# A change to a kernel

A Trainium2 kernel in raw Bass. Each change is traced through the code before it is run; then its result is given, and at the end why.

## The inputs

From the reference program:

~~~python
D_MODEL = 1024
BATCH = 1
SEQ = 512
DEPTH = 2
CTX_LEN = 256
GRID_W = 64
HEAD_DIM = 64
A_HEADS = 8
A_KV_HEADS = 2
A_WINDOW = 128
A_BLOCK = 128
B_HEADS = 8
NA_ROWS = 8
NA_COLS = 16
C_CH = 512
C_KSIZE = 31
M_HEADS = 4
M_DIM = 128
M_CHUNK = 128
N_BRANCH = 4
BRANCH_W = 512
N_EXPERTS = 16
EXPERT_FF = 1024
CAPACITY_FACTOR = 2
ROPE_BASE = 10000.0
LN_EPS = 1e-6
NEG_INF = -1e30
PROJ_SIZES = (A_HEADS * HEAD_DIM, A_KV_HEADS * HEAD_DIM, A_KV_HEADS * HEAD_DIM,
              B_HEADS * HEAD_DIM, B_HEADS * HEAD_DIM, B_HEADS * HEAD_DIM,
              2 * C_CH,
              M_HEADS * M_DIM, M_HEADS * M_DIM, M_HEADS * M_DIM, M_HEADS * M_DIM, 4 * M_HEADS)
PROJ_W = sum(PROJ_SIZES)
kernel_name = 'hybrid_dit_parallel_mixers_ec_moe'
_drawn_inputs = setup_inputs
def setup_inputs(seed: int = 0) -> dict:
    key = jax.random.key(seed)
    ks = jax.random.split(key, 40)
    f32 = jnp.float32
    D = D_MODEL
    beta = (8.0 * DEPTH) ** -0.25
    nrm = lambda k, shape, s: jax.random.normal(k, shape, f32) * s
    f_bias = jnp.linspace(3.0, 6.0, M_HEADS, dtype=f32)[None, :]
    mlstm_gate_b = jnp.concatenate([nrm(ks[10], (DEPTH, M_HEADS), 0.1), f_bias + nrm(ks[11], (DEPTH, M_HEADS), 0.1),
                                    nrm(ks[12], (DEPTH, M_HEADS), 0.1), f_bias + nrm(ks[13], (DEPTH, M_HEADS), 0.1)], axis=-1)
    return {
        'x': nrm(ks[0], (BATCH, SEQ, D), 1.0),
        'c': nrm(ks[1], (BATCH, D), 1.0),
        'ctx': nrm(ks[2], (BATCH, CTX_LEN, D), 1.0),
        'c_ctx': nrm(ks[3], (D,), 1.0),
        'w_mod': nrm(ks[4], (DEPTH, D, 6 * D), 0.5 * D ** -0.5),
        'b_mod': nrm(ks[5], (DEPTH, 6 * D), 0.02),
        'w_in': nrm(ks[6], (DEPTH, D, PROJ_W), D ** -0.5),
        'attn_sink': nrm(ks[7], (DEPTH, A_HEADS), 0.5),
        'na_rpb': nrm(ks[8], (DEPTH, B_HEADS, 2 * NA_ROWS - 1, 2 * NA_COLS - 1), 0.1),
        'conv_w': nrm(ks[9], (DEPTH, C_KSIZE, C_CH), C_KSIZE ** -0.5),
        'conv_b': nrm(ks[14], (DEPTH, C_CH), 0.02),
        'conv_ln_g': 1.0 + nrm(ks[15], (DEPTH, C_CH), 0.02),
        'conv_ln_b': nrm(ks[16], (DEPTH, C_CH), 0.02),
        'mlstm_gate_b': mlstm_gate_b,
        'w_branch': nrm(ks[17], (DEPTH, N_BRANCH, BRANCH_W, D), beta * BRANCH_W ** -0.5),
        'w_gate': nrm(ks[18], (DEPTH, D, N_BRANCH * D), D ** -0.5),
        'b_gate': nrm(ks[19], (DEPTH, N_BRANCH * D), 0.02),
        'w_out': nrm(ks[20], (DEPTH, D, D), beta * D ** -0.5),
        'ln1_g': 1.0 + nrm(ks[21], (DEPTH, D), 0.02),
        'ln1_b': nrm(ks[22], (DEPTH, D), 0.02),
        'w_router': nrm(ks[23], (DEPTH, D, N_EXPERTS), D ** -0.5),
        'w_exp_gate': nrm(ks[24], (DEPTH, N_EXPERTS, D, EXPERT_FF), D ** -0.5),
        'w_exp_up': nrm(ks[25], (DEPTH, N_EXPERTS, D, EXPERT_FF), D ** -0.5),
        'w_exp_down': nrm(ks[26], (DEPTH, N_EXPERTS, EXPERT_FF, D), beta * EXPERT_FF ** -0.5),
        'ln2_g': 1.0 + nrm(ks[27], (DEPTH, D), 0.02),
        'ln2_b': nrm(ks[28], (DEPTH, D), 0.02),
    }
def setup_inputs(seed=0):
    import zlib
    import numpy as np
    out = dict(_drawn_inputs(seed))
    spreads = {}
    factors = {'attn_sink': 64.0,
     'na_rpb': 64.0,
     'conv_b': 8.0,
     'conv_ln_g': 24.61,
     'conv_ln_b': 24.16,
     'b_gate': 8.0}
    for name, (base, spread) in spreads.items():
        noise = np.random.default_rng([zlib.crc32(name.encode()), seed]).standard_normal(out[name].shape)
        drawn = base * np.exp(spread * noise) if base else spread * noise
        out[name] = __import__('jax').numpy.asarray(drawn.astype(out[name].dtype))
    for name, factor in factors.items():
        out[name] = (out[name] * factor).astype(out[name].dtype)
    return out
~~~

## The kernel

This version passes the check below. Parts that the changes do not touch are left out, as marked.

~~~python
import concourse.bass as bass
from concourse import mybir
from contextlib import ExitStack, contextmanager
import numpy as np
P = 128
D = 1024
KD = D // P
DEPTH = 2
LAT, CTX = 512, 256
TOK = LAT + CTX
TL, TC = LAT // P, CTX // P
NT = TL + TC
# ... lines 13 to 21 left out
NBR = 4
# ... lines 23 to 51 left out
BRANCHES = (1, 2, 3, 0)
IN_ORDER = (10, 11, 12, 13, *range(10), *range(14, 22))
S_CONV, S_AB, S_D, S_O, S_MERGE = 0, 4, 14, 20, 22
# ... lines 55 to 62 left out
def scatters(j, b, per):
    if j == 0:
        return range(b - 1, b) if 1 <= b <= 2 * TL else range(0)
    c = 2 * TL + b // 2
    return range(c, c + 1) if b % 2 and c < per else range(0)
def scattered(c):
    return (c // TL, c % TL) if c < 2 * TL else ((c - 2 * TL) // TC, TL + (c - 2 * TL) % TC)
def ring_plan(l):
# ... lines 71 to 73 left out
    for q in range(IN_BLOCKS):
        if q in MOD_AB:
            plan += pair(*MOD_AB[q])
# ... lines 77 to 79 left out
    for it in range(2 * NBR):
        plan += [("gate", it, 0), ("gate", it, 1), ("branch", it)]
# ... lines 82 to 87 left out
MOD_AB = {5: (1, 0), 6: (1, 1), 7: (1, 2), 8: (1, 3), 9: (2, 0), 10: (2, 1), 11: (2, 2)}
# ... lines 89 to 93 left out
ORD = [{key: FIRST[l] + i for i, key in enumerate(PLAN[l])} for l in range(DEPTH)]
def split_block(l, q):
    return ORD[l]["in", q] if q < IN_BLOCKS else ORD[l]["gate", (q - IN_BLOCKS) // 2, (q - IN_BLOCKS) % 2]
LAYER_SIGNALS = """
mod_bias params_in mod_row mod_out x_in conv_zero rope_in bias_in0 bias_in1 a_moved a_scaled
a_max rows1_in router_in slots slots_out rows2_in acc_zero put_zero y_zero e_put e_val pair_in xg x2 x_out mod_cols modb_in mod_moved mod_stored modt_in mod_turned h_tmp h_hi h_done xhat_T
conv_glu rope_done rope_rot conv_sum conv_sq conv_sumsq a_exp a_scores a_probT a_turned a_out a_values m_cum
# ... lines 101 to 103 left out
p_var p_std z_gate r_cent r_exp e_sil q_var q_std conv_part ab_part d_part ab_out d_out
merge_part out_part ya_out ya_in yc_out yc_in conv_tapped x1_out x1_in pt_in0 pt_in1
""".split()
def tiles_out(l):
    return NT if l < DEPTH - 1 else TL
# ... lines 109 to 115 left out
def key_tiles(kind, n):
    lo, hi = local_keys(kind, n)
    return list(range(lo // P, hi // P)) + list(range(TL, NT))
def turn_groups(l):
    return [(u, b, min(2, len(key_tiles(kind, n)) - b)) for u, (kind, hh, n) in enumerate(head_pairs(l))
            for b in range(0, len(key_tiles(kind, n)), 2)]
def biased(l):
    return [u for u, (kind, hh, n) in enumerate(head_pairs(l)) if kind == "B" and n < TL]
def local_keys(kind, n):
    if n >= TL:
# ... lines 126 to 128 left out
    return max(n - 1, 0) * P, min(n + 2, TL) * P
class Chain:
    def __init__(self, eng, sem):
        self.eng, self.sem, self.n, self.at = eng, sem, 0, None
# ... lines 133 to 135 left out
    def wait(self, lag=0):
# ... lines 137 to 140 left out
        self.sem, self.before, self.now = sem, 0, 0
# ... lines 142 to 144 left out
    def at(self, v):
        return self.sem, v + self.before
    def next_layer(self):
        self.before, self.now = self.before + self.now, 0
# ... lines 149 to 167 left out
def build(nc, A, out):
# ... lines 169 to 173 left out
    with ctx:
# ... lines 175 to 180 left out
        def S(name, l=None):
            assert (name in LAYER_SIGNALS) == (l is not None), name
            return sems[name]
# ... lines 184 to 201 left out
        ps = ctx.enter_context(nc.psum_tensor("ps", [P, 8, 512], f32))
# ... lines 203 to 232 left out
        def mod_runs(g):
            runs = []
            for i, (layer, p) in enumerate(MOD_GROUPS[g]):
# ... lines 236 to 300 left out
        pick_l = [part[:, 0, g, :].rearrange("p (t e c) -> p t e c", t=TL, e=8) for g in range(2)]
# ... lines 302 to 332 left out
        AB_GROUPS = [(S_AB + b, j, 2, "f", "qA", 2 * b + j) for b in range(2) for j in range(2)]
        AB_GROUPS += [(S_AB + 2, j, 2, "f", "kA", j) for j in range(2)] + [(S_AB + 3, t, NT, "t", "vA", t) for t in range(NT)]
        AB_GROUPS += [(S_AB + 4 + b, j, 2, "f", "qB", 2 * b + j) for b in range(2) for j in range(2)]
        AB_GROUPS += [(S_AB + 6 + b, j, 2, "f", "kB", 2 * b + j) for b in range(2) for j in range(2)]
        AB_GROUPS += [(S_AB + 8 + b, t, NT, "t", "vB", (t, b)) for b in range(2) for t in range(NT)]
# ... lines 338 to 340 left out
        def group_parts(name, l, groups):
            return Parts(S(name, l), ring_used, [(ORD[l]["in", g[0]], g[1]) for g in groups],
                         {ORD[l]["in", g[0]]: g[2] for g in groups})
# ... lines 344 to 351 left out
        def gate_part(l, it, j):
            return ORD[l]["gate", it, j // 2], j % 2
# ... lines 354 to 356 left out
        class Split:
            def __init__(self, eng, which, tt=nc.gpsimd):
                self.eng, self.which, self.tt = eng, which, tt
            def mixers_from(self, l, q):
                self.eng.wait_ge(S("split_p"), l * MIX_SPLITS + q)
                state["split" + self.which, l] = q
            def mixers_to(self, l, end):
                key = "split" + self.which
                for q in range(state.get((key, l), 0), min(end, MIX_SPLITS)):
                    n = split_block(l, q)
                    if self.which == "hi":
                        self.eng.wait_ge(ring_in[n % RING], 16 * (n // RING + 1))
                        if q >= 2:
                            self.eng.wait_ge(ring_used, split_block(l, q - 2) + 1)
                        nc.scalar.activation(part[:, q % 2, 0, :], raw[:, n % RING, :], ACT.Copy).then_inc(S("split_h"), 1)
                    else:
                        self.eng.wait_ge(S("split_h"), l * (MIX_SPLITS + EXP_BLOCKS * E) + q + 1)
                        self.tt.tensor_tensor(part[:, q % 2, 1, :], raw[:, n % RING, :],
                                              part[:, q % 2, 0, :].bitcast(f32), ALU.subtract).then_inc(S("split_p"), 1)
                    state[key, l] = q + 1
# ... lines 377 to 380 left out
            def leave(self):
                self.eng.drain().then_inc(stage, 1)
                self.k += 1
                self.eng.wait_ge(stage, 4 * self.k)
        state = {}
        def layer(l):
            @block.sync
            def _(sp):
# ... lines 389 to 409 left out
                for key in PLAN[l]:
# ... lines 411 to 416 left out
                    else:
                        half, i = key[1] // NBR, BRANCHES[key[1] % NBR]
                        if key[0] == "gate":
# ... lines 420 to 436 left out
            def _(pool):
                st = state.setdefault("pool", Stages(pool))
                load = nc.gpsimd.dma_start
                split = Split(pool, "lo")
                def x_tile(l, t):
                    if l:
                        return x_d[t]
                    return A["x"][0, t * P:(t + 1) * P, :] if t < TL else A["ctx"][0, (t - TL) * P:(t - TL + 1) * P, :]
# ... lines 445 to 471 left out
                if l == 0:
                    for t in range(NT):
                        load(xall[:, t, :], x_tile(l, t)).then_inc(*S("x_in", l).by(16))
                if l == 0:
                    load(mod_bias[0:2, :], A["b_mod"][0:1, 0:MOD_FIRST * QC].to_broadcast([2, MOD_FIRST * QC])
                         ).then_inc(*S("mod_bias", l).by(16))
                if l:
                    pool.wait_ge(*S("mod_stored", l).at(0))
                    load_modt(l, 0, 4)
                load(conv_c[:, :, :], A["conv_c"][l]).then_inc(*S("params_in", l).by(16))
                load(gate_b[:, :], A["mlstm_gate_b"][l:l + 1, :].to_broadcast([P, 4 * MH])).then_inc(*S("params_in", l).by(16))
                load(sink_b[:, :], A["attn_sink"][l:l + 1, :].to_broadcast([P, HEADS])).then_inc(*S("params_in", l).by(16))
                load(mgate_b[:, :, :], A["b_gate"][l]).then_inc(*S("params_in", l).by(16))
                pool.wait_ge(*S("params_in", l).at(64))
                st.leave()
                if l == 0:
                    load_mod_bias(0)
# ... lines 489 to 496 stand in the diff
                    load_mod_bias(1)
                load(rope_t, A["rope"][:, 0:2 * LAT].rearrange("p (a n) -> p a n", a=2)).then_inc(*S("rope_in", l).by(16))
                load(rot, A["rope"][:, 2 * LAT:2 * LAT + P]).then_inc(*S("rope_in", l).by(16))
                pool.wait_ge(*S("rope_in", l).at(32))
                if l == 0:
                    store_mod(1)
                    load_mod_bias(2)
                    store_mod(2)
                pool.wait_ge(*S("conv_tapped", l).at(1))
                load(yc_d[:, :, 0:full * P], yc[:, :, 0:full * P]).then_inc(*S("yc_out", l).by(16))
                split.mixers_from(l, S_D)
                split.mixers_to(l, S_D + 1)
                pool.wait_ge(*S("yc_out", l).at(16))
                st.leave()
                withbias = biased(l)
                def load_bias(i):
                    _, hh, n = head_pairs(l)[withbias[i]]
# ... lines 514 to 516 left out
                for i in range(len(withbias)):
                    if i == 2:
                        split.mixers_to(l, S_D + 2)
# ... lines 520 to 527 left out
                split.mixers_to(l, S_O)
                if l == 0:
                    store_mod(3)
                split.mixers_to(l, S_O + 1)
# ... lines 532 to 535 left out
                split.mixers_to(l, S_O + 2)
                for i, (j, d, ch, outs) in enumerate(half_steps(l)):
# ... lines 538 to 545 left out
                split.mixers_to(l, S_MERGE + 1)
                st.leave()
                load(ys[:, 0:FB * TOK], ya_d).then_inc(*S("ya_in", l).by(16))
                if l == 0:
                    load_mod_bias(4)
                    for it, g in MOD_MERGE.items():
                        split.mixers_to(l, S_MERGE + 2 * it + 4)
# ... lines 553 to 555 left out
                split.mixers_to(l, MIX_SPLITS)
                st.leave()
                for v, src in enumerate((mod_d[l, 0:1, 2 * D:3 * D], mod_d[l, 1:2, 2 * D:3 * D],
# ... lines 559 to 575 left out
                for v, row in enumerate((slotR, affR)):
# ... lines 577 to 613 left out
                for v, src in enumerate((mod_d[l, 0:1, 5 * D:6 * D], mod_d[l, 1:2, 5 * D:6 * D],
# ... lines 615 to 627 left out
            def _(pe):
                st = state.setdefault("pe", Stages(pe))
                mm = nc.tensor.matmul
                n = FIRST[l]
                if l == 0:
                    pe.wait_ge(S("const_in"), 48)
                    pe.wait_ge(S("silu"), 1)
                taken = 0
                p0, v0, g0 = l * MIX_SPLITS, l * NV * E, l * NG * E
                def take(k=KD):
                    nonlocal n
                    pe.wait_ge(ring_in[n % RING], 16 * (n // RING + 1))
                    n += 1
                    return raw[:, (n - 1) % RING, :].rearrange("p (k n) -> p k n", k=k)
                def take_split():
                    nonlocal n, taken
                    pe.wait_ge(S("split_p"), p0 + taken + 1)
                    n, taken = n + 1, taken + 1
                    return [part[:, (taken - 1) % 2, v, :].rearrange("p (k n) -> p k n", k=KD) for v in range(2)]
                def passes(dst, pairs):
# ... lines 648 to 655 stand in the diff
                    return last
                def token_major(dst, w, c0, c1, t):
                    return passes(dst, [(h[:, k, t * P:(t + 1) * P], w[u][:, k, c0:c1]) for k in range(KD)
                                        for h, u in ((h_hi, 0), (h_hi, 1), (h_lo, 0))])
                full = tiles_out(l)
                even = [(0, TOK // 2, 0), (TOK // 2, TOK, 1)]
                some = even if full == NT else [(0, LAT, 0)]
                def mod_pair(g, i):
                    if g and i == 0:
                        pe.wait_ge(*S("mod_moved", 0).at(g))
                    ws = [take(), take()]
                    for k in range(KD):
                        for c in range(4):
                            last = mm(ps[32 * c:32 * c + 2, MOD_BANKS[g], i * P:(i + 1) * P], s2T[:, k, :],
                                      ws[c // 2][:, k, c % 2 * P:(c % 2 + 1) * P], start=k == 0, stop=k == KD - 1)
                            if k == KD - 1 and c % 2:
                                last.then_inc(ring_used, 1)
                def turn_modt(rows):
# ... lines 674 to 678 left out
                        w = take()
                        passes(psf[0:2, c * QC:(c + 1) * QC], [(s2T[:, k, :], w[:, k, :]) for k in range(KD)]).then_inc(ring_used, 1)
                    pe.wait_ge(*S("mod_row", l).at(MOD_FIRST // 2))
                    for v in range(2):
                        for k in range(KD):
                            o = (v * KD + k) * 2
                            last = nc.tensor.transpose(ps[:, 4, o:o + 2], mod_row[0:2, v * D + k * P:v * D + (k + 1) * P],
                                                       ident[0:2, 0:2])
                    last.then_inc(*S("mod_cols", l).by(1))
                else:
                    turn_modt(8 * KD)
                st.leave()
                for t in range(NT):
                    if t >= 2:
                        pe.wait_ge(*S("h_tmp", l).at(t - 1))
                    for k in range(KD):
                        last = nc.tensor.transpose(psf[:, t % 2 * D + k * P:t % 2 * D + (k + 1) * P],
                                                   xhat[:, t, k * P:(k + 1) * P], ident)
# ... lines 697 to 703 stand in the diff
                    for gate in range(2):
                        w = take_split()
# ... lines 706 to 714 stand in the diff
                        if g in between:
                            between[g]()
                        if b != block:
                            if b in ahead:
                                ahead[b]()
# ... lines 720 to 726 stand in the diff
                            last = token_major(ps[:, bank, 0:P + 4 * MH] if what == "vA" else ps[:, bank, 0:QC],
                                               w, 0, P + 4 * MH if what == "vA" else QC, j)
                        last.then_inc(*pa.by(ORD[l]["in", b], j))
                def rope(j):
                    if j == 0:
                        pe.wait_ge(*S("rope_in", l).at(32))
                        pe.wait_ge(*S("ab_out", l).at(6))
                    if j >= 1:
                        pe.wait_ge(*S("rope_done", l).at(j))
# ... lines 736 to 744 stand in the diff
                    u, b0, nb = gs[w]
                    kind, hh, t = us[u]
                    tiles = key_tiles(kind, t)
                    pe.wait_ge(*S("a_probT", l).at(w + 1))
                    if b0 == 0 and u >= 2:
                        pe.wait_ge(*S("a_out", l).at(u - 1))
                    for b in range(b0, b0 + nb):
                        for h2 in range(2):
                            c = hh // 2 * HD if kind == "A" else (2 * hh + h2) * HD
                            v = (vA if kind == "A" else vB)[:, tiles[b], c:c + HD]
                            last = mm(ps[h2 * HD:(h2 + 1) * HD, 6 + u % 2, 0:P], v,
                                      probT[:, w % NTURN, (2 * (b - b0) + h2) * P:(2 * (b - b0) + h2 + 1) * P],
                                      start=b == 0, stop=b == len(tiles) - 1)
                    last.then_inc(*S("a_values", l).by(1))
                for s in range(len(us) + TLAG):
                    if s < len(us):
                        kind, hh, t = us[s]
# ... lines 762 to 769 left out
                        if hi > lo:
                            for h2, (q, k) in enumerate(qk):
                                mm(ps[:, h2, 0:hi - lo], q, k[:, lo:hi], start=True, stop=True)
                        for h2, (q, k) in enumerate(qk):
# ... lines 774 to 792 left out
                def conv_sum():
                    pe.wait_ge(*S("yc_in", l).at(16))
                    for a, b, bk in cuts:
                        last = passes(ps[:, 6 + bk, 0:b - a], [(ones, y_v[2][:, j, a:b]) for j in range(FB)])
                    last.then_inc(*S("conv_sum", l).by(1))
                def conv_square(j):
# ... lines 799 to 801 left out
                    for a, b, bk in cuts:
                        last = mm(ps[:, 6 + bk, 0:b - a], ones, csq[:, j % 2, a:b], start=j == 0, stop=j == FB - 1)
                    last.then_inc(*S("conv_sumsq", l).by(1))
                project("d_part", D_GROUPS, S("d_out", l), 2,
                        {4: conv_sum, **{6 + 2 * j: lambda j=j: conv_square(j) for j in range(FB)}},
                        {} if l else {b: lambda at=at: mod_pair(*at) for b, at in MOD_D.items()})
                st.leave()
                for d, tri in enumerate((upper, lower)):
# ... lines 810 to 844 left out
                for i, (j, d, ch, outs) in enumerate(hs):
# ... lines 846 to 895 left out
                for it in range(2 * NBR):
# ... lines 897 to 900 left out
                    for j in range(FB):
# ... lines 902 to 905 left out
                        feature_major(4 * (g % 2), wg, j % 2 * P, some).then_inc(*pa.by(*gate_part(l, it, j)))
# ... lines 907 to 912 left out
                        for a, b, bk in some:
                            last = passes(ps[:, 4 * (g % 2) + 2 + bk, 0:b - a],
# ... lines 915 to 918 left out
                    if l == 0 and it in MOD_MERGE:
                        pe.wait_ge(*S("z_part", l).at(g - 1))
                        mod_pair(MOD_MERGE[it], 0)
# ... lines 922 to 924 left out
                for t in range(full + 2):
# ... lines 926 to 932 left out
                    if l == 0 and t >= full:
                        mod_pair(7, t - full)
# ... lines 935 to 953 left out
                if l == 0:
                    mod_pair(7, 2)
                    mod_pair(7, 3)
# ... lines 957 to 962 left out
                for k in range(KD):
                    for c in range(3 if full == NT else 2):
                        if g >= 4:
                            pe.wait_ge(*S("g_out", l).at(g - 3))
                        ts = range(TL) if c < 2 else range(TC)
                        passes(ps[:, g % 4, :],
                               [(x[:, t if c < 2 else TL + t, k * P:(k + 1) * P],
# ... lines 970 to 976 left out
                def scatter(c, bank, rows):
                    half, t = scattered(c)
                    at = slice(half * NCH, (half + 1) * NCH)
                    if t < TL:
                        last = passes(ps[:, bank, :], [(put[rows, t * P:(t + 1) * P], y[rows, at]) for y in (y_hi, y_lo)])
                    else:
                        last = mm(ps[:, bank, :], put_ctx[rows, (t - TL) * P:(t - TL + 1) * P], y_ctx[rows, at], start=True, stop=True)
# ... lines 984 to 990 left out
                with turns(pe, E // 2) as i:
                    for j in range(2):
                        pe.wait_ge(*S("xg", l).at(i * 4 + 2 * j + 2))
                        for b in range(EXP_BLOCKS):
# ... lines 995 to 1000 left out
                            if b < 8:
                                bank, (x_hi, x_lo) = b // 2, (xg_hi, xg_lo)
                            else:
                                bank, (x_hi, x_lo) = 5 + b % 2, (hd_hi, hd_lo)
# ... lines 1005 to 1008 left out
                            for a, (x, y) in enumerate(pairs):
                                last = mm(ps[:, bank, :], x, y, start=kh == 0 and a == 0, stop=kh == 1 and a == len(pairs) - 1)
# ... lines 1011 to 1021 left out
                for c in range(per):
                    pe.wait_ge(*S("e_acc", l).at(E // 2 * per + 1 + max(c - 3, 0)))
                    scatter(c, c % 4, slice(0, P) if c < 2 * TL else rows_of[1][1])
# ... lines 1025 to 1028 left out
            def _(act):
# ... lines 1030 to 1032 left out
                split = Split(act, "hi")
# ... lines 1034 to 1040 left out
                for t in range(NT):
                    act.wait_ge(*S("var", l).at(t + 1))
                    fn(stat[:, t % 2, 15:16], stat[:, t % 2, 14:15], ACT.Sqrt).then_inc(*S("std", l).by(1))
                st.leave()
                def modulate(dst, t, base, v, done):
                    s = 0 if t < TL else 1
                    for k in range(KD):
                        last = fn(dst[:, k, :], psf[:, base + k * P:base + (k + 1) * P], ACT.Identity,
                                  bias=modc[:, v, k, s:s + 1], scale=modc[:, v + 1, k, s:s + 1])
                    last.then_inc(*done.by(1))
                if l:
                    split.mixers_to(l, 2)
                for u in range(NT):
                    if l == 0:
                        split.mixers_to(l, max(u - 3, 0))
                    act.wait_ge(*S("xhat_T", l).at(u + 1))
                    if u >= 2:
                        act.wait_ge(*S("h_done", l).at(u - 1))
# ... lines 1059 to 1077 stand in the diff
                            between[g]()
# ... lines 1079 to 1085 stand in the diff
                        elif what == "vB":
                            t, half = idx
                            last = fn(vB[:, t, half * QC:(half + 1) * QC], ps[:, bank, 0:QC], ACT.Copy)
                        elif what == "vD":
                            t, half = idx
                            last = fn(vD[:, t, 2 * half:2 * half + 2, 0:P],
                                      ps[:, bank, 0:QC].rearrange("p (h n) -> p h n", h=2), ACT.Copy)
                        else:
                            dst = {"qA": y_v[0], "kA": kA, "qB": y_v[1], "kB": kB, "qD": y_v[3], "kD": kD}[what]
                            scale = QSCALE if what in ("qA", "qB") else MSCALE if what == "kD" else 1.0
                            if what[0] == "q" and not ctx_out:
                                last = fn(dst[:, idx, 0:LAT], ps[:, bank, :], ACT.Copy, scale=scale)
                            else:
                                last = fn(even(dst[:, idx, :]), ps[:, bank:bank + 2, 0:TOK // 2], ACT.Copy, scale=scale)
# ... lines 1100 to 1106 stand in the diff
                for s in range(len(us) + TLAG):
                    while s >= TLAG and g < len(gs) and gs[g][0] == s - TLAG:
                        nb = gs[g][2]
                        act.wait_ge(*S("a_turned", l).at(g + 1))
                        if g >= NTURN:
                            act.wait_ge(*S("a_values", l).at(g - NTURN + 1))
                        fn(probT[:, g % NTURN, 0:2 * nb * P], ps[:, 4 + g % 2, 0:2 * nb * P], ACT.Copy
                           ).then_inc(*S("a_probT", l).by(1))
                        g += 1
                    if s < len(us):
                        kind, hh, t = us[s]
                        lo, hi = local_keys(kind, t)
                        sf = soft[:, s % NSOFT, :]
                        act.wait_ge(*S("a_max", l).at(s + 1))
                        for h2 in range(2):
                            nm = sf[:, 4 + h2:5 + h2]
                            if kind == "A":
                                fn(sf[:, 8 + h2:9 + h2], sink_b[:, 2 * hh + h2:2 * hh + h2 + 1], ACT.Exp, bias=nm)
# ... lines 1125 to 1127 left out
                        if s == 4:
                            split.mixers_to(l, S_D + 2)
# ... lines 1130 to 1147 left out
                copies("d_part", D_GROUPS, S("d_out", l), 2,
# ... lines 1149 to 1155 left out
                split.mixers_to(l, S_O + 2)
                act.wait_ge(*S("m_exps", l).at(1))
                for i, (j, d, ch, outs) in enumerate(half_steps(l)):
# ... lines 1159 to 1180 left out
                for g in range(2 * full):
# ... lines 1182 to 1189 left out
                    if t == full - 1 and not half:
                        split.mixers_to(l, S_O + 3)
                st.leave()
                split.mixers_to(l, S_MERGE + 2)
                pa = merge_parts(l)
                g = 0
                for it in range(2 * NBR):
                    for j in range(FB):
# ... lines 1198 to 1201 left out
                        bank, bcol = 4 * (g % 2), mgate_b[:, BRANCHES[it % NBR], col:col + 1]
                        if ctx_out:
                            last = fn(even(mg_s[:, g % 2, :]), ps[:, bank:bank + 2, 0:TOK // 2], ACT.Sigmoid, bias=bcol)
                        else:
                            last = fn(mg_s[:, g % 2, 0:LAT], ps[:, bank, :], ACT.Sigmoid, bias=bcol)
                        last.then_inc(*S("z_gate", l).by(1))
                        if j % 2:
                            split.mixers_to(l, S_MERGE + 2 * it + j // 2 + 3)
# ... lines 1210 to 1247 left out
                def turn(i, final):
                    fn(stat[:, 0, 17:18], ones[:, 0:1], ACT.Silu)
                    for s in range(body):
# ... lines 1251 to 1263 left out
                        if b >= 10:
# ... lines 1265 to 1267 left out
                            act.wait_ge(*S("e_comb", l).at(i * per + ((per if j else 2 * TL) + 1)))
# ... lines 1269 to 1277 left out
                with turns(act, E // 2 - 1) as i:
                    turn(i, False)
                turn(E // 2 - 1, True)
# ... lines 1281 to 1287 left out
            def _(dve):
# ... lines 1289 to 1298 left out
                def result(bank, v):
                    if ctx_out:
                        return ps[:, bank:bank + 2, 0:TOK // 2], even(v)
                    return ps[:, bank, :], v[:, 0:LAT]
# ... lines 1303 to 1335 left out
                                        float(v % 2), None, ALU.add)
                if l == 0:
                    dve.wait_ge(*S("mod_bias", l).at(16))
                    for c in range(0, MOD_FIRST, 2):
                        dve.wait_ge(ring_used, c + 2)
                        V.tensor_tensor(mod_row[0:2, c * QC:(c + 2) * QC], psf[0:2, c * QC:(c + 2) * QC],
                                        mod_bias[0:2, c * QC:(c + 2) * QC], ALU.add).then_inc(*S("mod_row", l).by(1))
                    dve.wait_ge(*S("mod_cols", l).at(1))
                    for v in range(2):
                        src = ps[:, 4, v * 2 * KD:(v + 1) * 2 * KD].rearrange("p (k s) -> p k s", k=KD)
                        V.tensor_scalar(modc[:, v, :, :], src, float(v % 2), None, ALU.add)
                else:
                    take_modt(0, 4)
                st.leave()
                for u in range(NT):
                    if l == 0 and u == 1:
                        move_mod(0)
                    dve.wait_ge(*S("h_hi", l).at(u + 1))
# ... lines 1354 to 1360 stand in the diff
                taps = [(tap, j, src, dst, size) for c in range(2) for tap in range(KS) for j in (2 * c, 2 * c + 1)
# ... lines 1362 to 1368 stand in the diff
                                               csg[:, LAT:TOK], ALU.mult)
                    last.then_inc(*S("conv_glu", l).by(1))
                def convolve(count):
                    for _ in range(min(count, len(taps))):
                        tap, j, src, dst, size = taps.pop(0)
                        y = yc[:, j, dst:dst + size]
                        x = cpad[:, j, src + tap:src + tap + size]
                        if tap == 0:
                            if j % 2 == 0 and dst == 0:
                                dve.wait_ge(*S("conv_glu", l).at(j + 2))
                            own(V.tensor_scalar(y, x, conv_c[:, j, 0:1], conv_c[:, j, KS:KS + 1], ALU.mult, ALU.add))
                        else:
                            own.wait(chains - 1)
                            own(V.scalar_tensor_tensor(y, x, conv_c[:, j, tap:tap + 1], y, ALU.mult, ALU.add))
                dve.wait_ge(*S("conv_zero", l).at(1))
                split.mixers_from(l, 2)
                split.mixers_to(l, 3)
                glu(0)
                glu(1)
                split.mixers_to(l, 4)
                convolve(16)
                split.mixers_to(l, S_AB + 1)
                convolve(4)
                glu(2)
                convolve(8)
                glu(3)
                convolve(4)
                split.mixers_to(l, S_AB + 2)
                def rope(j):
                    q = y_v[0][:, j, 0:LAT] if j < FB else kA[:, j - FB, 0:LAT]
                    dve.wait_ge(*S("rope_rot", l).at(j + 1))
                    own.wait()
                    V.tensor_tensor(rope_s, ps[:, 6, :], rope_t[:, 1, :], ALU.mult).then_inc(*S("rope_done", l).by(1))
                    own(V.tensor_tensor(q, q, rope_t[:, 0, :], ALU.mult))
                    own.wait()
                    dve.wait_ge(*S("rope_done", l).at(j + 1))
# ... lines 1405 to 1418 stand in the diff
                split.mixers_to(l, S_D)
                for j in range(S_D - S_AB - 7, 6):
                    rope(j)
                st.leave()
                us, gs, withbias = head_pairs(l), turn_groups(l), biased(l)
                ends = [max(i for i, v in enumerate(gs) if v[0] == u) + 1 for u in range(len(us))]
                for s in range(len(us) + OLAG):
                    if s < len(us):
                        kind, hh, t = us[s]
                        lo, hi = local_keys(kind, t)
                        nl = hi - lo
                        sf = soft[:, s % NSOFT, :]
                        dve.wait_ge(*S("a_scores", l).at(s + 1))
                        if s >= NPROB:
                            dve.wait_ge(*S("a_turned", l).at(ends[s - NPROB]))
                        if s in withbias:
                            i = withbias.index(s)
                            dve.wait_ge(*S(f"bias_in{i % 2}", l).at(16 * (i // 2 + 1)))
# ... lines 1437 to 1481 left out
                for d, runs in enumerate((((0, 4, 2), (2, 0, 4)), tuple((j, NT - 1 - j, 1) for j in range(NT)))):
# ... lines 1483 to 1514 left out
                for d, c in enumerate(dirs):
# ... lines 1516 to 1520 left out
                for d, c in enumerate(dirs):
# ... lines 1522 to 1539 left out
                for d, c in enumerate(dirs):
# ... lines 1541 to 1660 left out
                def affine(x, row_g, row_b, done):
                    own(V.tensor_tensor(x, x, row_g, ALU.mult))
                    own.wait()
                    done(V.tensor_tensor(x, x, row_b, ALU.add))
                for t in range(full + 1):
                    if t < full:
# ... lines 1667 to 1669 left out
                        V.tensor_tensor(tmp, psf[:, t % 2 * D:(t % 2 + 1) * D], rows1[:, t // TL, :], ALU.mult
# ... lines 1671 to 1725 left out
                for t in range(full):
                    if t < TL:
                        cap, picks = CAPL, [(pick_l[g][:, t, :, :], 8 * g, 8) for g in range(2)]
                    else:
                        cap, picks = CAPC, [(pick_c[:, t - TL, :, :], 0, E)]
# ... lines 1731 to 1748 left out
                def add(c, bank, base):
# ... lines 1750 to 1752 left out
                    V.tensor_tensor(a, a, ps[:, bank, :], ALU.add).then_inc(*S("e_acc", l).by(1))
                def turn(i, final):
                    for s in range(body):
# ... lines 1756 to 1773 left out
                        if b == 10:
                            dve.wait_ge(*S("e_comb", l).at(i * per + ((per if j else 2 * TL) + 1)))
# ... lines 1776 to 1809 left out
                with turns(dve, E // 2 - 1) as i:
                    turn(i, False)
                turn(E // 2 - 1, True)
# ... lines 1813 to 1817 left out
                for t in range(full):
                    x, a = x2v[:, t, :], acc[:, t, :]
                    own(V.tensor_tensor(a, a, rows2[:, t // TL, :], ALU.mult))
# ... lines 1821 to 1835 left out
def _layouts(inputs):
# ... lines 1837 to 1845 left out
    for i, (name, half) in enumerate([("qA", 0), ("qA", 1), (None, 0), (None, 0), ("qB", 0), ("qB", 1), ("kB", 0), ("kB", 1),
# ... lines 1847 to 1885 left out
    a["rope"] = np.concatenate([np.cos(ang), np.sin(ang), rot], axis=1).astype(f)
    return a
def kernel(**inputs):
    import concourse.bacc as _bacc
    from concourse.bass_utils import run_bass_kernel_spmd as _run
    inputs = {n: np.asarray(v) for n, v in inputs.items()}
    arrays = _layouts(inputs)
    nc = _bacc.Bacc("TRN2", target_bir_lowering=False, num_devices=1)
    args = {n: nc.dram_tensor(f"in_{n}", v.shape, mybir.dt.from_np(v.dtype), kind="ExternalInput").ap()
            for n, v in arrays.items()}
    out = nc.dram_tensor("out_x", (1, LAT, D), mybir.dt.float32, kind="ExternalOutput").ap()
    build(nc, args, out)
    r = _run(nc, [{f"in_{n}": v for n, v in arrays.items()}], core_ids=[0])
    return r.results[0]["out_x"]
~~~

## The check

Each version is built for the chip and then run in the instruction-level simulator with its race detector on. The run must end, and the outputs must be finite and agree with the reference within bounds. A version can fail by a data race, a semaphore race, a deadlock, NaN or inf, wrong values, a read of memory that it has not written, or a refusal by the build. The simulator fills memory that was never written with NaN and refuses most reads of bytes that still belong to an earlier tile.

## Change 1, to the kernel above

~~~diff
--- before.py
+++ after.py
@@ -489,8 +489,6 @@
                 nc.gpsimd.memset(cpad, 0.0).then_inc(*S("conv_zero", l).by(1))
                 if l == 0:
                     store_mod(0)
-                split.mixers_to(l, 1)
-                st.leave()
                 split.mixers_to(l, 2)
                 if l == 0:
                     stored(0)
@@ -648,8 +646,10 @@
                     for i, (a, b) in enumerate(pairs):
                         last = mm(dst, a, b, start=i == 0, stop=i == len(pairs) - 1)
                     return last
-                def feature_major(bank, w, c, toks):
-                    for a, b, bk in toks:
+                def feature_major(bank, w, c, toks, ready=()):
+                    for i, (a, b, bk) in enumerate(toks):
+                        if ready:
+                            pe.wait_ge(*S("h_done", l).at(ready[i]))
                         last = passes(ps[:, bank + bk, 0:b - a],
                                       [(w[u][:, k, c:c + P], h[:, k, a:b]) for k in range(KD)
                                        for u, h in ((0, h_hi), (0, h_lo), (1, h_hi))])
@@ -697,7 +697,6 @@
                     last.then_inc(*S("xhat_T", l).by(1))
                     if l == 0 and t < 2:
                         mod_pair(0, t)
-                st.leave()
                 pa = conv_parts(l)
                 toks = [(0, LAT, 0), (LAT, TOK, 1)] if full == NT else [(0, LAT, 0)]
                 for c in range(2):
@@ -706,9 +705,11 @@
                         for j in (2 * c, 2 * c + 1):
                             if c and not gate:
                                 pe.wait_ge(*S("conv_glu", l).at(j - 1))
-                            feature_major(4 * (j % 2) + 2 * gate, w, j % 2 * P, toks
+                            if j == 1 and not gate:
+                                pe.wait_ge(*S("h_done", l).at(NT))
+                            feature_major(4 * (1 - j % 2) + 2 * gate, w, j % 2 * P, toks, (TL, NT) if j + gate == 0 else ()
                                           ).then_inc(*pa.by(ORD[l]["in", S_CONV + 2 * c + gate], j % 2))
-                def project(name, groups, done, depth, between={}, ahead={}):
+                def project(name, groups, done, depth, between={}, ahead={}, turn=0):
                     pa = group_parts(name, l, groups)
                     block, w = None, None
                     for g, (b, j, _, kind, what, _) in enumerate(groups):
@@ -720,7 +721,7 @@
                             block, w = b, take_split()
                         if g >= depth:
                             pe.wait_ge(*done.at(g - depth + 1))
-                        bank = 2 * (g % depth)
+                        bank = 2 * ((g + turn) % depth)
                         if kind == "f":
                             last = feature_major(bank, w, j * P, some if what[0] == "q" else even)
                         else:
@@ -736,9 +737,9 @@
                     src = y_v[0][:, j, 0:LAT] if j < FB else kA[:, j - FB, 0:LAT]
                     mm(ps[:, 6, :], rot, src, start=True, stop=True).then_inc(*S("rope_rot", l).by(1))
                 project("ab_part", AB_GROUPS, S("ab_out", l), 3,
-                        {0: lambda: pe.wait_ge(*S("conv_glu", l).at(3)), 2: lambda: pe.wait_ge(*S("conv_glu", l).at(4)),
+                        {0: lambda: pe.wait_ge(*S("conv_glu", l).at(3)), 1: lambda: pe.wait_ge(*S("conv_glu", l).at(4)),
                          **{ROPE_AT[j]: lambda j=j: rope(j) for j in range(6)}},
-                        {} if l else {b: lambda at=at: mod_pair(*at) for b, at in MOD_AB.items()})
+                        {} if l else {b: lambda at=at: mod_pair(*at) for b, at in MOD_AB.items()}, turn=2)
                 st.leave()
                 us, gs = head_pairs(l), turn_groups(l)
                 def values(w):
@@ -1059,19 +1060,18 @@
                     modulate(htmp[:, u % 2, :, :], u, u % 2 * D, 0, S("h_tmp", l))
                     act.wait_ge(*S("h_tmp", l).at(u + 1))
                     fn(h_hi[:, :, u * P:(u + 1) * P], htmp[:, u % 2, :, :], ACT.Copy).then_inc(*S("h_hi", l).by(1))
-                st.leave()
                 pa = conv_parts(l)
                 for j in range(FB):
                     act.wait_ge(*pa.of(ORD[l]["in", S_CONV + j // 2 * 2 + 1], j % 2))
                     if j >= 1:
                         act.wait_ge(*S("conv_glu", l).at(j))
-                    b = 4 * (j % 2) + 2
+                    b = 4 * (1 - j % 2) + 2
                     last = fn(csg[:, 0:LAT], ps[:, b, :], ACT.Sigmoid)
                     if ctx_out:
                         last = fn(csg[:, LAT:TOK], ps[:, b + 1, 0:CTX], ACT.Sigmoid)
                     last.then_inc(*S("conv_sig", l).by(1))
                     split.mixers_to(l, S_CONV + j + 3)
-                def copies(name, groups, done, depth, between={}):
+                def copies(name, groups, done, depth, between={}, turn=0):
                     pa = group_parts(name, l, groups)
                     for g, (b, j, count, _, what, idx) in enumerate(groups):
                         if g in between:
@@ -1079,7 +1079,7 @@
                         if l == 0 and what == "vB" and idx == (TL, 0):
                             act.wait_ge(*S("mod_stored", 0).at(64 * sum(len(mod_runs(k)) for k in range(3))))
                         act.wait_ge(*pa.of(ORD[l]["in", b], j))
-                        bank = 2 * (g % depth)
+                        bank = 2 * ((g + turn) % depth)
                         if what == "vA":
                             fn(vA[:, idx, :], ps[:, bank, 0:P], ACT.Copy)
                             last = fn(gates[:, idx, :], ps[:, bank, P:P + 4 * MH], ACT.Copy)
@@ -1100,7 +1100,7 @@
                         last.then_inc(*done.by(1))
                         if j == count - 1:
                             split.mixers_to(l, min(b + 3, S_D + 1 if b < S_D else S_O + 1))
-                copies("ab_part", AB_GROUPS, S("ab_out", l), 3)
+                copies("ab_part", AB_GROUPS, S("ab_out", l), 3, turn=2)
                 st.leave()
                 us, gs = head_pairs(l), turn_groups(l)
                 g = 0
@@ -1354,7 +1354,6 @@
                     c = slice(u * P, (u + 1) * P)
                     V.tensor_tensor(h_lo[:, :, c], htmp[:, u % 2, :, :], h_hi[:, :, c].bitcast(f32), ALU.subtract
                                     ).then_inc(*S("h_done", l).by(1))
-                st.leave()
                 split = Split(dve, "lo", V)
                 segs = [(0, 0, LAT), (LSEG, LAT, CTX)] if ctx_out else [(0, 0, LAT)]
                 chains = 2 * len(segs)
@@ -1362,7 +1361,7 @@
                         for src, dst, size in segs]
                 def glu(j):
                     dve.wait_ge(*S("conv_sig", l).at(j + 1))
-                    b = 4 * (j % 2)
+                    b = 4 * (1 - j % 2)
                     last = V.tensor_tensor(cpad[:, j, HALO:HALO + LAT], ps[:, b, :], csg[:, 0:LAT], ALU.mult)
                     if ctx_out:
                         last = V.tensor_tensor(cpad[:, j, LSEG + HALO:LSEG + HALO + CTX], ps[:, b + 1, 0:CTX],
@@ -1405,14 +1404,15 @@
                     own(V.tensor_tensor(q, q, rope_s, ALU.add))
                 share = -(-len(taps) // (S_D - S_AB - 3))
                 for q in range(S_AB + 2, S_D - 1):
-                    convolve(share)
+                    convolve(share - share // 2)
+                    if q >= S_AB + 6:
+                        if q == S_AB + 6:
+                            dve.wait_ge(*S("rope_in", l).at(32))
+                        rope(q - S_AB - 6)
+                    convolve(share // 2)
                     split.mixers_to(l, q + 1)
                     if l == 0 and q in (9, 12):
                         move_mod({9: 1, 12: 2}[q])
-                    if q == S_AB + 6:
-                        dve.wait_ge(*S("rope_in", l).at(32))
-                    if q >= S_AB + 6:
-                        rope(q - S_AB - 6)
                 assert not taps
                 own.wait()
                 dve.drain().then_inc(*S("conv_tapped", l).by(1))
~~~

### Trace

1. The hunks, in order.
 - Pool: `split.mixers_to(l, 1)` and `st.leave()` go; `mixers_to(l, 2)` now follows `store_mod(0)` directly.
 - PE: `feature_major` gains `ready`, with waits on `h_done`.
 - PE: the `st.leave()` after the transposes goes.
 - PE: conv banks become `4 * (1 - j % 2) + 2 * gate`; `h_done` at NT is awaited for j=1, gate 0.
 - PE: `project` gains `turn`; the `conv_glu` 4 wait moves from group 2 to group 1; `ab_part` uses turn 2.
 - ACT: one `st.leave()` goes; the sigmoid bank and the `copies` banks change alike.
 - DVE: one `st.leave()` goes; the `glu` bank changes.
 - DVE: each q of the convolve loop is split in two, with `rope(q - S_AB - 6)` between the halves, ahead of `split.mixers_to(l, q + 1)`.

2. Stage counting. `leave` does `self.k += 1` and `wait_ge(stage, 4 * self.k)`. One call is removed from each of pool, PE, ACT and DVE. Every remaining round still has four increments. The counts agree in both layers.

3. What the barrier gave PE: h_hi and h_lo complete. PE now starts with c=0, gate=0, j=0 and ready=(TL, NT)=(4,6). With toks (0,512,0),(512,768,1), the first cut waits for `h_done` 4, tokens 0..511, and the second for 6. In layer 1 toks has only the first cut, so only 4 is awaited, and the cut reads tokens 0..511. Then j=1, gate 0 waits for 6. Is h_hi covered too? DVE waits `h_hi` at u+1 before the subtract that increments `h_done`, so both are covered. ACT writing h_hi columns 512..767 meanwhile touches other bytes.

4. PSUM of the first product. Transposes use `psf[:, t % 2 * D ...]`: banks 0,1 for even t and 2,3 for odd. ACT may still read these for t=4,5. The new first product writes bank 4, then 5 after `h_done` 6. j=1 writes 0,1 after `h_done` 6; DVE got there through `h_hi` 6, which ACT issued after waiting `h_tmp` 6. Bank reads by ACT are therefore finished. Gate 1 uses 6,7 for j=0 and 2,3 for j=1, also after 6.

5. Could bank 4..7 still hold modulation data? `mod_row` and bank 4's column transposes are consumed before the surviving earlier `st.leave()`. `mod_pair(0, 0..1)` writes `MOD_BANKS[0]`, whose value is left out. Its reader `move_mod(0)` stands at u==1 on DVE, ahead of the operation that makes `h_done` 2; the Trainium skill calls VectorE's queue strict FIFO, and the DRAIN warning concerns reading results, which PE does not do here. Waiting for 4 therefore puts the bank's reader behind PE's writes, whatever bank it is.

6. Conv bank reuse. j=2, gate 0 writes 4,5 after `conv_glu` 1, meaning `glu(0)` has read 4,5 and, through `conv_sig` 1, ACT has read 6,7. j=3 writes 0,1 after `conv_glu` 2. ACT's `b = 4 * (1 - j % 2) + 2` gives 6,2,6,2 and DVE's `b` gives 4,0,4,0, matching PE's 4/6 and 0/2. csg is rewritten only after `conv_glu` j.

7. Hand-over to `ab_part`. Turn 2, depth 3: g=0 bank 4, g=1 bank 0, g=2 bank 2, g=3 bank 4. g=0 waits `conv_glu` 3, freeing 4..7; g=1 waits 4, freeing 0..3; g=2 follows g=1. `copies` has the same turn. `done.at(g - depth + 1)` for g=3 waits `ab_out` 1, the copy out of bank 4. Rope's bank 6 lies outside 0..5. `d_part` keeps turn 0 on both sides behind a barrier.

8. Split handover. Pool makes q=0 and 1, needing `split_h` 1 and 2. In layer 0 ACT reaches `mixers_to(l, 2)` at u=5, before its `xhat_T` wait, with no dependence on Pool's later work. DVE waits `split_p` for 2 through `mixers_from(l, 2)` before making q=2, so the increments of different engines stay ordered. PE's take of block 0 needs only q=0, and Pool's `store_mod(0)` depends on DVE at u=1, which PE has already fed by then. No cycle.

9. Other accesses after the removed barrier. csg is written by ACT only after a gate product, hence after `h_done` 6; cpad by DVE after all h work and `conv_zero`; yc likewise. Pool's loads of `rope_t` and `rot` can now land earlier, in layer 1 right after q=1. Do they share bytes with xhat or htmp? The allocations are left out; nothing printed shows an overlap. The same applies to part's second low half, though its high half was already written by ACT before the old barrier.

10. Convolve counts. Layer 0 taps: 2*31*2*2=248, less 32 gives 216, and share is ceil(216/7)=31, split 16+15; seven trips take 217. Layer 1: 124-32=92, share 14, split 7+7, total 98. `assert not taps` holds. Chains: `own.wait(chains - 1)` leaves at most 3 outstanding; inserted rope operations only push the earlier write of the same y further back. rope's own `own.wait()` covers reuse of rope_s and q.

11. Does `rope(0)` ahead of `mixers_to(l, 11)` stall? At q=10, DVE has made blocks up to 9. It waits `rope_rot` 1, which PE makes at group `ROPE_AT[0]`. Groups: blocks 4..6 give 0..5, block 7 gives 6..11, blocks 8,9 give 12..15, block 10 starts at 16. `between[g]()` runs before `take_split`, so ROPE_AT[0] up to 16, [1] up to 18 and [2] up to 20 work. PE's `ab_out` 6 wait is met by group 5. The values of ROPE_AT are left out, so a later group would be a deadlock but none is shown.

12. Modulation in layer 0: q=9's `move_mod(1)` still follows `mixers_to(l, 10)`, and block 9's `mod_pair(2,0)` waits `mod_moved` 2 from it, before rope(0). `move_mod(2)` at q=12 follows rope(2); its pairs are at blocks 9..11, and no printed PE step before rope(2) waits on it.

13. Weighing. Every printed dependency of the removed barrier is replaced: h by `h_done` 4 and 6, banks by the swapped order and the moved `conv_glu` wait. The remaining doubts are the hidden ROPE_AT and the placement of rope_t. The riskiest new access is the first conv product beside the unfinished h tiles, closed by `pe.wait_ge(*S("h_done", l).at(ready[i]))` and bank 4. The forecast is a pass.

Verdict before the run: it passes the check (chance of passing: 73 in 100).

### Result

The version passed the check.

## Why change 1 passed

A near version failed with a data race:

~~~text
PsumBankConflict: PSUM bank conflict (core 0): DVE READ(ps) and the earlier PE WRITE(ps) both use PSUM bank 0, partitions 0-31, and nothing orders them: the earlier instruction is PE instruction #600 and engine DVE is only synchronized with PE instructions through #576.
Prior Instruction I-1766 :  PE Matmult out=[dt.float32@ps_set:[[4096, 128], [1, 384]]] in=[dt.float32r@hx_set+5376:[[12288, 128], [1, 384]], dt.float32r@part_set+3840:[[8192, 128], [1, 128]]] start_tensor_calc=False stop_tensor_calc=True tile_size=(128, 128) tile_position=(0, 0) 
[cut]
~~~

From that version to this one:

~~~diff
--- before.py
+++ after.py
@@ -710,5 +710,5 @@
                             feature_major(4 * (1 - j % 2) + 2 * gate, w, j % 2 * P, toks, (TL, NT) if j + gate == 0 else ()
                                           ).then_inc(*pa.by(ORD[l]["in", S_CONV + 2 * c + gate], j % 2))
-                def project(name, groups, done, depth, between={}, ahead={}):
+                def project(name, groups, done, depth, between={}, ahead={}, turn=0):
                     pa = group_parts(name, l, groups)
                     block, w = None, None
@@ -722,5 +722,5 @@
                         if g >= depth:
                             pe.wait_ge(*done.at(g - depth + 1))
-                        bank = 2 * (g % depth)
+                        bank = 2 * ((g + turn) % depth)
                         if kind == "f":
                             last = feature_major(bank, w, j * P, some if what[0] == "q" else even)
@@ -738,7 +738,7 @@
                     mm(ps[:, 6, :], rot, src, start=True, stop=True).then_inc(*S("rope_rot", l).by(1))
                 project("ab_part", AB_GROUPS, S("ab_out", l), 3,
-                        {0: lambda: pe.wait_ge(*S("conv_glu", l).at(3)), 2: lambda: pe.wait_ge(*S("conv_glu", l).at(4)),
+                        {0: lambda: pe.wait_ge(*S("conv_glu", l).at(3)), 1: lambda: pe.wait_ge(*S("conv_glu", l).at(4)),
                          **{ROPE_AT[j]: lambda j=j: rope(j) for j in range(6)}},
-                        {} if l else {b: lambda at=at: mod_pair(*at) for b, at in MOD_AB.items()})
+                        {} if l else {b: lambda at=at: mod_pair(*at) for b, at in MOD_AB.items()}, turn=2)
                 st.leave()
                 us, gs = head_pairs(l), turn_groups(l)
@@ -1072,5 +1072,5 @@
                     last.then_inc(*S("conv_sig", l).by(1))
                     split.mixers_to(l, S_CONV + j + 3)
-                def copies(name, groups, done, depth, between={}):
+                def copies(name, groups, done, depth, between={}, turn=0):
                     pa = group_parts(name, l, groups)
                     for g, (b, j, count, _, what, idx) in enumerate(groups):
@@ -1080,5 +1080,5 @@
                             act.wait_ge(*S("mod_stored", 0).at(64 * sum(len(mod_runs(k)) for k in range(3))))
                         act.wait_ge(*pa.of(ORD[l]["in", b], j))
-                        bank = 2 * (g % depth)
+                        bank = 2 * ((g + turn) % depth)
                         if what == "vA":
                             fn(vA[:, idx, :], ps[:, bank, 0:P], ACT.Copy)
@@ -1101,5 +1101,5 @@
                         if j == count - 1:
                             split.mixers_to(l, min(b + 3, S_D + 1 if b < S_D else S_O + 1))
-                copies("ab_part", AB_GROUPS, S("ab_out", l), 3)
+                copies("ab_part", AB_GROUPS, S("ab_out", l), 3, turn=2)
                 st.leave()
                 us, gs = head_pairs(l), turn_groups(l)
~~~

The easiest place to break is the hand-over from the conv branch to `ab_part`. `4 * (1 - j % 2)` now puts the last conv pair, j=3, in banks 0 and 1 (values) and 2 and 3 (gates). j=2 uses banks 4 to 7.

PE's group 0 waits only for `conv_glu` 3, which frees banks 4 to 7. With `turn=2`, `2 * ((g + turn) % depth)` sends group 0 to bank 4, group 1 to bank 0 and group 2 to bank 2. The `conv_glu` 4 wait, moved to key 1, stands before the first write to banks 0 to 3. `copies` takes the same turn, so ACT reads where PE wrote.

The near version kept `2 * (g % depth)` and the wait at key 2, so group 0 wrote bank 0 after `conv_glu` 3 only. Its message has a PE write of 384 columns and a DVE read in bank 0, unordered. `part_set+3840` is 2048 + 7·256: low part, k=7, slot 0, column 0, which fits block 4, j=0, the last pass. The DVE read is likely `glu(3)`.

The rule comes from the message and the PSUM page: engines sharing a bank and quadrant must be ordered. In the kernel before the change, j=3 sat in banks 4 to 7 and `conv_glu` 3 freed banks 0 to 3, so the old order was sound.

The trace in hindsight. The forecast was right. Step 7 decided it: groups 0 to 3 in banks 4, 0, 2, 4, with `conv_glu` 3 and 4 ahead of the right banks. Step 6 supplied the flipped conv layout. Step 13 names the first conv product as the riskiest access, though the near version broke at step 7's place. No step's conclusion is false, but the last sentence of step 5 words the order backwards: waiting for `h_done` 4 puts PE's writes behind the bank's reader `move_mod(0)`, not the reader behind the writes.

Steps 5, 9, 11 and 12 rested partly on left-out lines: `MOD_BANKS`, the allocations, `ROPE_AT` and `move_mod`. The pass settles in the simulator that the hidden `ROPE_AT` does not deadlock with `rope` ahead of the split, and that the earlier `rope_t` and `rot` loads raise no reported race. It settles nothing about the chip.

To carry over. When a change swaps which PSUM banks a phase uses last, list the next phase's first write to each bank and check that the wait before it covers that bank's last reader, on both the producing and the copying engine.
